# A change to a kernel

A Trainium2 kernel in Tile. Each change is traced through the code before it is run; then its result is given, and at the end why.

## The inputs

From the reference program:

~~~python
D_MODEL = 1024
BATCH = 1
SEQ = 512
DEPTH = 2
N_MIXERS = 4
RMS_EPS = 1e-6
LN_EPS = 1e-5
NEG_INF = -1e30
BIG = 1e9
D_FF = -(-8 * D_MODEL // (3 * 256)) * 256
CONV_WIDTH = 31
NSA_HEAD_DIM = 64
NSA_HEADS = D_MODEL // NSA_HEAD_DIM
NSA_KV_GROUPS = 4
NSA_CMP_BLOCK = 32
NSA_CMP_STRIDE = 16
NSA_SLC_BLOCK = 64
NSA_TOP_N = 16
NSA_LOCAL_BLOCKS = 2
NSA_WINDOW = 512
NSA_Q_CHUNK = 32
NSA_PROJ = NSA_HEADS * NSA_HEAD_DIM + 6 * NSA_KV_GROUPS * NSA_HEAD_DIM + 3 * NSA_HEADS
ROPE_THETA = 500000.0
ROPE_DIMS = NSA_HEAD_DIM // 4
S5_GROUP = 16
S5_STATE = 64
S5_N_GROUPS = D_MODEL // S5_GROUP
POOL_WINDOWS = (2, 4, 8, 16)
POOL_GROUP = D_MODEL // len(POOL_WINDOWS)
kernel_name = 'hybrid_conv_nsa_s5_pool_trunk'
~~~

The reference program's inputs, by name, type and shape:

~~~text
x: float32 [1, 512, 1024]
positions: int32 [512]
norm_mix: float32 [2, 1024]
norm_ffn: float32 [2, 1024]
ffn_w_in: float32 [2, 1024, 5632]
ffn_w_out: float32 [2, 2816, 1024]
conv_w_in: float32 [1, 1024, 2048]
conv_b_in: float32 [1, 2048]
conv_w_dw: float32 [1, 31, 1024]
conv_b_dw: float32 [1, 1024]
conv_ln_g: float32 [1, 1024]
conv_ln_b: float32 [1, 1024]
conv_w_out: float32 [1, 1024, 1024]
nsa_w_in: float32 [1, 1024, 2608]
nsa_q_gain: float32 [1, 64]
nsa_k_gain: float32 [1, 3, 64]
nsa_cmp_pos: float32 [1, 2, 32, 64]
nsa_cmp_w1: float32 [1, 2, 2048, 64]
nsa_cmp_b1: float32 [1, 2, 64]
nsa_cmp_w2: float32 [1, 2, 64, 64]
nsa_w_out: float32 [1, 1024, 1024]
s5_lam_re: float32 [0, 64, 64]
s5_lam_im: float32 [0, 64, 64]
s5_log_step: float32 [0, 64]
s5_b_re: float32 [0, 64, 64, 16]
s5_b_im: float32 [0, 64, 64, 16]
s5_c_re: float32 [0, 64, 16, 64]
s5_c_im: float32 [0, 64, 16, 64]
s5_d: float32 [0, 1024]
s5_w_glu: float32 [0, 1024, 2048]
s5_b_glu: float32 [0, 2048]
pool_w: float32 [0, 4, 256, 256]
pool_scale: float32 [0, 1024]
~~~

## The kernel

This version passes the check below. Parts that the changes do not touch are left out, as marked.

~~~python
import math
from contextlib import ExitStack
import numpy as np
import concourse.bass as bass
import concourse.tile as tile
from concourse import mybir
from concourse._compat import with_exitstack
F32 = mybir.dt.float32
F32R = mybir.dt.float32r
BF16 = mybir.dt.bfloat16
I32 = mybir.dt.int32
AF = mybir.ActivationFunctionType
ALU = mybir.AluOpType
AX = mybir.AxisListType
PSUM = bass.MemoryType.PSUM
P = 128
T = 512
D = 1024
NK = 8
FF = 2816
NF = 22
DH = 64
TAPS = 31
NCMP = 31
NEG = -1e30
RMS_EPS = 1e-6
LN_EPS = 1e-5
SCALE = DH ** -0.5
V_NM0, V_NF0, V_NM1, V_NF1 = 0, 8, 16, 24
V_BA, V_BG, V_BDW, V_LNG, V_LNB = 32, 40, 48, 56, 64
V_QG, V_KG, V_CB = 72, 73, 76
V_INVF, V_SGN = 78, 79
NVEC = 80
C_ID = 0
C_CADD = 128
C_CMUL = C_CADD + 256
NCST = C_CMUL + 128
N_MASK = 0
N_VM = 128
N_SEL = N_VM + 256
N_ST = N_SEL + 64
N_E = N_ST + 12
NNSA = N_E + 768
DVE_CONV = (0, 2, 3)
POOL_CONV = (1,)
PE_CONV = (4, 5, 6, 7)
SHARED = {2: 9, 3: 13}
SHIFTED = (3,)
TAPS_AT = {2: (4, 3), 3: (4, 3), 4: (4, 3), 5: (4, 3), 6: (4, 3), 7: (4, 3)}
LN_ORDER = (0, 1, 2, 3)
BAND_BUFS = 3
SPLIT = {7: 2}
EH = 2
CONV_AT = {4: ("s", "d3"), 6: ("n0",), 7: ("n1", "c4"),
           8: ("w", "c5", "c6", "p", "m0", "m1", "g0", "g1", "n2", "n3", "c7", "m2", "m3", "t", "g2", "g3")}
NLN = len(LN_ORDER)
PH_B = 48
NPH = PH_B + 8 * len(PE_CONV)
WARM0 = 10
WARMS = {"t": 2, "r": 5}
SUM_V = (0, 3)
QV_ORDER = (0, 1, 2, 3, 4, 5, 6, 7, 8, 9)
VW = (304, 256)
NSA_HOOKS = ("", "", "a", "b", "", "", "", "lc")
Q_MID = {0: ("oa", "kz"), 1: ("ob",), 2: ("k0", "k1", "cm", "kr"), 4: ("s2", "qz", "m", "v3"), 5: ("qr",),
         6: ("s3", "v4"), 7: ("n1", "s4", "v5")}
Q_END = {0: ("ka",), 1: ("kc",), 2: ("k2", "k3", "v2"), 3: ("k4", "k5"), 4: ("qa",), 5: ("qc", "o"), 6: ("n0",),
         7: ("p", "p0")}
VHOOKS = (((("s5", "p1"), "z1", (), ("zr", "z2")), ("p4", (), (), ()),
           ("z3", "p5", ("n2", "p6"), ("n3", "p2", "p3", "p7"))),
          (((), (), "S0", "S1"), ("S2", "S3", ("S4", "p8"), "S5"), ((), "S6", "S7", ())))
EVAC_V = ((1, 3), (1, 3))
STK_P = (0,)
ATT = {
    "PE": "f11:2 f01:2 a S00 S01 S03 b C:2 S02 c S12 f00:1 O2:2 O0:2 O1:2 O3:2 S13 S11 S10 f2:1 d f10:1",
    "DVE": "a R13:1 r02:1 R11:1 R10:1 b Ef10:2 L:3 R00 R01 r12:1 Ef01:2 R03 R02 r10:1 c R12 d r00",
    "ACT": "X02:1 Ef00:2 H:3 a Ef2:2 X13:1 X12:1 Ef11:2 b X00 X10:1 X11:1 X01 c X03 d",
    "POOL": "W02:1 a b W12:1 c W10:1 d W00",
}
W_AT = (14, 16)
# ... lines 81 to 92 stand in the diff
UC = NO * P
QU = QCOLS // UC
OUT_SEQ = (1, 4, 2, 3, 5, 6, 7)
OUT_RAW = {1: 0, 4: 1, 7: 3}
OUT_SUMS = ((2, 3, (2,)), (3, 3, (2, 0)), (5, 3, (2, 0, 1)), (6, 0, (2,)))
OUT_NEW = tuple(z[0] for z in OUT_SUMS)
PLAIN = [[(m, f) for m, a, b in z for f in range(a, b)] for z in (
    ((0, 0, 4), (1, 0, 4)), ((2, 0, 4), (0, 4, 6), (1, 4, 6)), ((2, 4, 6), (3, 0, 6)), ((4, 0, 6), (5, 0, 2)),
    ((5, 2, 6), (6, 0, 4)), ((6, 4, 6), (7, 0, 6)))]
PLAIN_AT = {(4, 1): 3, (3, 0): 4, (5, 1): 5}
PAIRS = [range(i, min(i + 2, NO)) for i in range(0, NO, 2)]
def _two_pi_pieces():
    rest, out = 2.0 * math.pi, []
    for _ in range(4):
        e = math.floor(math.log2(rest))
        q = 2.0 ** (e - 4)
        piece = math.floor(rest / q) * q
        out.append(piece)
        rest -= piece
    out.append(float(np.float32(rest)))
    return out
@with_exitstack
def trunk(ctx: ExitStack, tc: tile.TileContext, A, out):
    nc = tc.nc
    cst = ctx.enter_context(tc.tile_pool(name="cst", bufs=1))
    xp = ctx.enter_context(tc.tile_pool(name="xp", bufs=1))
    wp = ctx.enter_context(tc.tile_pool(name="wp", bufs=3))
    tp = ctx.enter_context(tc.tile_pool(name="tp", bufs=2))
    hx = [ExitStack()]
    hps = [hx[0].enter_context(tc.tile_pool(name="hp", bufs=1, reuse_waits="tile"))]
    cnt = [0]
    def nm(s):
        cnt[0] += 1
        return f"{s}_{cnt[0]}"
    units = []
    def add(name, i, cols):
        units.append((A[name][i], cols))
    for i in range(4):
        add("cw_s", i, 512)
    for i in range(14):
        add("cw_in", i, 1024)
    for i in range(4):
        add("cw_os", i, 1024)
    for i in range(4):
        add("cw_o", i, 1024)
    def quarter(l, q, u):
        return A["fw_q"][l * 4 + q][:, UC * u:UC * u + UC], UC
    def add_ffn(l):
        for i in range(4):
            add("fw_s", l * 4 + i, 1024)
        n = 2 * (NREG - 2) + NST
        for i in range(n):
            add("fw_in", l * n + i, 1024)
        for i in range(3):
            add("fw_p", l * len(PLAIN) + i, 1024)
        for z in OUT_SEQ:
            for u in range(QU):
                if z in OUT_RAW:
                    units.append(quarter(l, OUT_RAW[z], u))
                if (z, u) in PLAIN_AT:
                    add("fw_p", l * len(PLAIN) + PLAIN_AT[z, u], 1024)
    add_ffn(0)
    for i in range(4):
        add("nw_s", i, 1024)
    for i in range(4):
        add("nw_k", i, 1024)
    for z in QV_ORDER:
        if z < 8:
            add("nw_q", z, 1024)
        else:
            w = VW[z - 8]
            add(f"nw_v{z - 8}a", 0, 3 * w)
            add(f"nw_v{z - 8}a", 1, 3 * w)
            add(f"nw_v{z - 8}b", 0, 2 * w)
    for i in range(8):
        add("nw_o", i, 1024)
    add_ffn(1)
    raws, raw_dma, split, los = {}, {}, {}, set()
    pin = {}
    def after(a, b):
# ... lines 173 to 186 left out
        t = wp.tile([P, 1024], F32, tag="wr", name=f"wr{i}")
# ... lines 188 to 222 left out
    x = [xp.tile([P, T], F32, tag=f"x{m}", name=f"x{m}") for m in range(NK)]
    for m in range(NK):
# ... lines 225 to 230 left out
    wdw = cb.tile([P, NK * TAPS], F32, name="wdw")
# ... lines 232 to 245 left out
        held(nc.tensor.matmul(ps, wh, xh, start=first, stop=False))
        held(nc.tensor.matmul(ps, wh, xl, start=False, stop=False))
        held(nc.tensor.matmul(ps, wl, xh, start=False, stop=last))
# ... lines 249 to 268 left out
    hh, hl = [None] * NK, [None] * NK
# ... lines 270 to 276 left out
        sq = acc if m == 0 else tp.tile([P, T], F32, tag="sq", name=nm("sq"))
# ... lines 278 to 287 left out
        return tp.tile([P, T], F32, tag="acc", name=nm("acc"), bufs=1)
# ... lines 289 to 305 left out
    def proj_start(pool, tag, xh, xl, hooks=None, pre=None, low_last=False):
# ... lines 307 to 310 left out
        for i in range(4):
            wh, wl = next_w()
            for k2 in range(2):
                k = 2 * i + k2
                if pre and k + 1 < NK:
                    pre(k + 1)
                for m in range(4):
                    c = slice(k2 * T + m * P, k2 * T + (m + 1) * P)
                    if low_last:
                        first, last = k == 0, k == NK - 1
# ... lines 321 to 329 left out
                    mm3(pss[m], wh[:, c], wl[:, c], xh[k], xl[k], k == 0, k == NK - 1)
# ... lines 331 to 337 left out
    def proj_tile(pool, tag, xh=None, xl=None, mid=None, fixed=False):
# ... lines 339 to 341 left out
        for k in range(NK):
            c = slice(k * P, (k + 1) * P)
            if fixed:
# ... lines 345 to 347 left out
                kept(nc.tensor.matmul(ps, wl[:, c], xh[k], start=False, stop=k == NK - 1))
            else:
                mm3(ps, wh[:, c], wl[:, c], xh[k], xl[k], k == 0, k == NK - 1)
# ... lines 351 to 375 left out
    def conv_module():
        acc = new_acc()
        with ExitStack() as cx:
# ... lines 379 to 385 left out
            u = [cp.tile([P, 32 + T], F32, tag=f"u{i}", name=f"u{i}") for i in range(NK)]
            for i in range(NK):
                nc.gpsimd.memset(u[i][:, :32], 0.0)
            vch = [t[:, 32:] for t in u]
            vt = [None] * NK
# ... lines 391 to 397 left out
            for k in range(NK):
# ... lines 399 to 403 left out
                for m in range(2):
                    c = slice(k % 2 * 256 + m * P, k % 2 * 256 + (m + 1) * P)
                    mm3(pend[m], wh[:, c], wl[:, c], hh[k], hl[k], k == 0, k == NK - 1)
                sum_x(k, acc, nc.vector, k in SUM_V)
            held = ct.tile([P, 1], F32, name="held", bufs=1)
            tc.keep_in_program_order(nc.gpsimd.tensor_copy(held, hl[NK - 1][:, :1]))
# ... lines 410 to 614 left out
            def at(i):
                for z in CONV_AT.get(i, ()):
                    if z == "s":
                        ln_shift(LN_ORDER[0])
                    elif z == "p":
                        some_taps(len(taps))
                    elif z[0] == "d":
                        conv_on_v(int(z[1:]))
                    elif z == "t":
                        ln_tok()
                    elif z == "w":
                        sh["w"] = pc.tile([P, T], F32, tag="pc", name="warm")
                    elif z[0] == "n":
                        sh[z] = ln_stat(LN_ORDER[int(z[1:])])
                    elif z[0] == "m":
                        ln_sum(int(z[1:]), sh["n" + z[1:]])
                    elif z[0] == "g":
# ... lines 632 to 635 left out
            for i in range(1, NK):
# ... lines 637 to 651 left out
            glu(NK - 1, *pend)
            after_glu(NK - 1)
# ... lines 654 to 660 left out
            w_hi(18)
            w_lo(18)
            rs, mr = ln_rows()
            px.close()
            po = cx.enter_context(tc.tile_pool(name="po", bufs=6, space=PSUM, reuse_waits="tile"))
            ah, al = [], []
            chain = {sh["end"].ins.engine: sh["end"]}
            def kept(z):
                chain[z.ins.engine] = after(z, chain.get(z.ins.engine))
                return z
            def ln_low(i):
                h_, l_, y = box[i]
                kept(nc.vector.tensor_tensor(l_, y, h_, ALU.subtract))
            def ln_out(i):
                if i in PE_CONV:
                    vch[i] = cp.tile([P, T], F32, tag="c", bufs=4, name=f"c{i}")
                    kept(nc.vector.tensor_tensor(by_phase(vch[i]), vt[i], by_phase(mr), ALU.subtract))
                else:
                    kept(nc.vector.tensor_tensor(vch[i], vch[i], mr, ALU.subtract))
                pin[ALU] = kept(nc.vector.tensor_tensor(vch[i], vch[i], rs, ALU.mult))
                y = ct.tile([P, T], F32, tag="A", bufs=3, name=f"lny{i}")
                if i == 0:
                    box["a"] = [cp.tile([P, NK, T], F32R, tag="bd", bufs=BAND_BUFS, name=f"a{s}") for s in range(2)]
                h_, l_ = (z[:, i, :] for z in box["a"])
                for z in (h_, y):
                    pin[AF] = kept(nc.scalar.activation(z, vch[i], AF.Silu, scale=v(V_LNG + i), bias=v(V_LNB + i)))
                box[i] = h_, l_, y
                ah.append(h_)
                al.append(l_)
                if i:
                    ln_low(i - 1)
                if i == NK - 1:
                    ln_low(i)
            box = {}
            pss = proj_start(po, "po", ah, al, pre=ln_out, low_last=True)
            state["behind"] = None
            pin.clear()
            acc = new_acc()
            follow = dict(chain) | {last["pool"].ins.engine: last["pool"]}
            def table(dt):
                return cp.tile([P, 8, 68], dt, tag="uf", bufs=len(PE_CONV), name=nm("tab")).rearrange(
                    "p a b -> p (a b)")[:, :T]
            tables = list(rope_tables(table, lambda z: after(z, follow[z.ins.engine])))
            for m in range(NK):
                ps = pss[m] if m < 4 else proj_tile(po, "po", ah, al)
                nc.vector.tensor_tensor(x[m], x[m], ps, ALU.add)
                finish_x(m, V_NF0, acc, nc.vector)
                for _ in range(3 if m > 2 else 0):
                    if tables:
                        tables.pop(0)()
            assert not tables
        return acc
    def ffn(acc, gnext, layer):
        gcol = (V_NF0, V_NF1)[layer]
        H = T // 2
        pe = tc.keep_in_program_order
        with ExitStack() as cx:
            fp = cx.enter_context(tc.tile_pool(name="fp", bufs=1, side="right", reuse_waits="tile"))
            ft = cx.enter_context(tc.tile_pool(name="ft", bufs=1, side="right", reuse_waits="tile"))
            pm = cx.enter_context(tc.tile_pool(name="fpm", bufs=6, space=PSUM, reuse_waits="tile"))
            pa = cx.enter_context(tc.tile_pool(name="fpa", bufs=2, space=PSUM, reuse_waits="tile"))
            so = cx.enter_context(tc.tile_pool(name="so", bufs=1, side="right", reuse_waits="tile"))
            sx = ExitStack()
            sb = sx.enter_context(tc.tile_pool(name="sb", bufs=1, side="right", reuse_waits="tile"))
            sw = sx.enter_context(tc.tile_pool(name="sw", bufs=1, side="right", reuse_waits="tile"))
            box = {}
            def norm_1():
                with tc.high_priority(offset=200):
                    box["r"] = norm_a(acc, pa, "pa")
            def norm_2():
                box["R"] = norm_b(box["r"], pa, "pa")
            hold[0] = "pe"
            pss = proj_start(pm, "pm", hh, hl, {FFN_H[0]: norm_1, FFN_H[1]: norm_2})
            hold[0] = False
            R = box["R"]
            ah, al, ys = {}, {}, {}
            def divide(f, pool):
                ah[f] = pool.tile([P, T], F32R, tag=f"ah{f}", name=nm("ah"))
                al[f] = pool.tile([P, T], F32R, tag=f"al{f}", name=nm("al"))
                held(nc.scalar.activation(ah[f], ys[f], AF.Copy))
# ... lines 741 to 749 stand in the diff
                return ys[f]
            def act(f, pG, pU):
                g = ft.tile([P, T], F32, tag="g", name=nm("g"))
                nc.vector.tensor_tensor(g, pG, R, ALU.mult)
                nc.scalar.activation(g, g, AF.Silu)
                y = new_y(f)
                nc.vector.tensor_tensor(y, pU, R, ALU.mult)
                nc.vector.tensor_tensor(y, y, g, ALU.mult)
                if f < EARLY:
                    with tc.high_priority(offset=-60):
                        divide(f, fp)
            bo = []
            def operand(c):
                z, zt = (sw.tile([P, 2 * T], F32, tag="gagb"[c % 2 * 2:][:2] + e, name=nm("z")) for e in "hl")
                for i in range(2):
                    nc.vector.scalar_tensor_tensor(z[:, i * T:(i + 1) * T], x[c + 4 * i], v(gcol + c + 4 * i), R,
                                                   ALU.mult, ALU.mult)
                b11, b12, b21, b22 = (z[:, i * H:(i + 1) * H] for i in range(4))
                nc.vector.tensor_tensor(zt[:, :T].rearrange("p (a b) -> p a b", a=2),
                                        z[:, :T].rearrange("p (a b) -> p a b", a=2),
                                        z.rearrange("p (a b) -> p a b", a=2)[:, :, H:], ALU.subtract)
                nc.vector.tensor_tensor(zt[:, T:T + H], zt[:, :H], b22, ALU.add)
                nc.vector.tensor_tensor(zt[:, T + H:], b21, zt[:, T:T + H], ALU.subtract)
                o_ = sb.tile([P, NB, 2, H], F32R, tag=f"bo{c}", name=nm("bo"))
                h_, l_ = o_[:, :, 0, :], o_[:, :, 1, :]
                nc.scalar.activation(h_[:, 0], b11, AF.Copy, scale=-1.0)
                nc.vector.scalar_tensor_tensor(l_[:, 0], b11, -1.0, h_[:, 0], ALU.mult, ALU.subtract)
                for d, e in ((slice(1, 3), z[:, T:]), (slice(3, NB), zt)):
                    e = e.rearrange("p (a b) -> p a b", b=H)
                    nc.scalar.activation(h_[:, d], e, AF.Copy)
                    nc.vector.tensor_tensor(l_[:, d], e, h_[:, d], ALU.subtract)
                bo.append(o_)
            S, S2, raw, part = {}, {}, {}, {}
            def fw_x(n):
                return A["fw_x"][layer * NST + n]
            def s_load(n):
                if n < NST:
                    raw[n] = sw.tile([P, T], F32, tag="r22", bufs=2, name=nm("r22"))
                    nc.sync.dma_start(raw[n], fw_x(n)[:, :T])
            sums = {}
            def s_base(k, u, eng=None):
                p, q_, _ = OUT_SUMS[k]
                n = "S6" if p == 6 else "S"
                if k == 0 and u < 3:
                    sums[n, u] = so.tile([P, 2 * T], F32, tag="S", bufs=3, name=nm("So"))[:, :UC]
                else:
                    sums[n, u] = fo.tile([P, UC], F32, tag=f"{n}{u}", name=nm("So"))
                pe((eng or nc.sync).dma_start(sums[n, u], quarter(layer, q_, u)[0]))
            def s_more(k, u):
                p, _, qs = OUT_SUMS[k]
                pe(nc.gpsimd.dma_start(sums["S6" if p == 6 else "S", u], quarter(layer, qs[-1], u)[0], accum_op=ALU.add))
            def s_pre(n):
                if n < NST:
                    S[n] = so.tile([P, 2 * T], F32, tag="S", bufs=3, name=nm("S"))
                    pe(nc.gpsimd.dma_start(S[n], fw_x(n)[:, :2 * T]))
                else:
                    s_base(0, n - NST, nc.gpsimd)
            def s_acc(n):
                if n < NST:
                    pe(nc.gpsimd.dma_start(S[n].rearrange("p (a b) -> p a b", a=2),
                                           fw_x(n)[:, None, 2 * T:].to_broadcast([P, 2, T]), accum_op=ALU.add))
                else:
                    s_more(0, n - NST)
            def s_add(n):
                if n < NST:
                    w = raws[u0 + n]
                    t = S2[n] = sw.tile([P, 2 * T], F32, tag="S2", name=nm("S2"))
                    pe(nc.vector.tensor_tensor(t[:, :T], S[n][:, :T], w[:, :T], ALU.add))
                    pe(nc.vector.tensor_tensor(t[:, T:], t[:, :T], w[:, T:2 * T], ALU.add))
            def s_part(n, key, *of):
                h_ = sw.tile([P, len(of) * T], F32R, tag=key + "h", name=nm("sh"))
                l_ = sw.tile([P, len(of) * T], F32R, tag=key + "l", name=nm("sl"))
                for i, z in enumerate(of):
                    c = slice(i * T, (i + 1) * T)
                    pe(nc.scalar.activation(h_[:, c], z, AF.Copy))
                    pe(nc.vector.tensor_tensor(l_[:, c], z, h_[:, c], ALU.subtract))
                part[n, key] = (h_, l_)
            def s_g1(n):
                if n < NST:
                    s_part(n, "ga", S[n][:, :T], S2[n][:, :T])
# ... lines 830 to 851 left out
            def tail(q):
                product(q["a"], part[q["n"], "gc"], 0, 6, False, True)
                def post():
                    y, g = new_y(NREG + q["n"]), q["g"]
# ... lines 856 to 905 left out
            u0 = state["next"] + 2 * (NREG - 2)
# ... lines 907 to 909 left out
            for f in range(2, NREG):
                mids = []
                for z in range(2):
                    mids.append(proj_tile(pm, "pm"))
                    i = 2 * (f - 2) + z
                    if i in OPERAND_AT:
                        with tc.high_priority(offset=-120):
                            operand(OPERAND_AT[i])
                    if i < 2:
                        s_acc(i)
                    if i == 2 * (NREG - 2) - 2:
                        s_add(0)
                    if i == 2 * (NREG - 2) - 1:
# ... lines 923 to 934 left out
            def plain(w, blocks, k0=0):
                wh, wl = w
                for k, (m, f) in enumerate(blocks, k0):
# ... lines 938 to 940 left out
                    mm3(pss[m], wh[:, c], wl[:, c], ah[f], al[f], f == 0, f == EARLY + LATE - 1)
# ... lines 942 to 953 left out
            def half(h, i, t):
                return ys[EARLY + LATE + NO * h + i][:, t * H:(t + 1) * H]
# ... lines 956 to 1007 left out
            def out_add(p, j):
# ... lines 1009 to 1013 left out
                if gnext is None:
                    if p == 5:
                        pe(nc.sync.dma_start(out[m], x[m]))
                    elif p in (6, 7):
                        pe(nc.sync.dma_start(out[m][:, t * H:(t + 1) * H], xs))
                elif p in (5, 7):
# ... lines 1020 to 1039 left out
            for f in range(EARLY, EARLY + LATE):
# ... lines 1041 to 1061 left out
            for n, (p, u) in enumerate(slots):
# ... lines 1063 to 1066 left out
                elif state["next"] < state["end"]:
# ... lines 1068 to 1075 left out
                if p == "P":
                    plain(w, PLAIN[u])
                    behind.extend(lambda m=m: keep_plain(m) for m, f in PLAIN[u] if f == EARLY + LATE - 1)
# ... lines 1079 to 1105 left out
    def nsa(acc, gnext):
# ... lines 1107 to 1512 left out
        def v_mm(hf, wn, pst, k0, n, w, hooks):
            wh, wl = wn
            both = w > 256
            for t in range(4):
                for k in range(k0, k0 + n):
# ... lines 1518 to 1520 left out
                    sp = k == NK - 1 and (both or t % 2 == 1)
# ... lines 1522 to 1527 left out
                ends = hf == 0 and k0 + n == NK
# ... lines 1529 to 1578 left out
        def run(*zs):
            for z in zs:
                if isinstance(z, tuple):
                    run(*z)
                elif z in extra:
# ... lines 1584 to 1721 left out
        def core(work):
# ... lines 1723 to 1729 left out
            for w in range(1, last_w + 1):
                for e, q in ATT.items():
                    for z in q.split():
# ... lines 1733 to 1736 left out
                        elif 0 <= n < N and (n or z[0] not in "SRXrW") and (z != "C" or n % 2 == 0) and (z not in "HL" or n % 2):
# ... lines 1738 to 1769 left out
            def do(e, z, n, fn):
# ... lines 1771 to 1774 left out
                elif z[0] == "S":
                    score_mm(U_(n, int(z[1])), int(z[2]))
                    rings["S"].append([("R" + z[1:], n)])
                elif z[0] in "RXrW":
                    {"R": score_max, "X": score_exp, "r": inverse, "W": weigh}[z[0]](U[n, int(z[1])], int(z[2]))
                elif z[0] == "f":
                    flip(both(n), z)
                    rings["p2"].append([("E" + z, n)])
                elif z[0] == "E":
                    flipped(both(n), z[1:], e)
                    rings[FLIPS[z[1:]][0]].append([(f"O{kc}", n) for _, kc in FLIPS[z[1:]][1:]])
                elif z[0] == "O":
# ... lines 1787 to 1828 left out
        with ExitStack() as sx:
            po = pool(sx, "apo", 8, space=PSUM, **rw)
            acc = new_acc()
            for m in range(NK):
# ... lines 1833 to 1875 left out
def _layout(a):
    f = {k: np.asarray(a[k]) for k in a}
    o = {}
    o["xT"] = f["x"][0].T.reshape(NK, P, T)
# ... lines 1880 to 1901 left out
    bdw = f["conv_b_dw"][0].reshape(NK, 16, 8)
# ... lines 1903 to 1905 left out
    o["wdw"] = wdw.reshape(TAPS, NK, P).transpose(2, 1, 0).reshape(P, NK * TAPS)
# ... lines 1907 to 1919 left out
    def tiles(w):
        n = w.shape[1] // P
        return w.reshape(NK, P, n, P).transpose(2, 1, 0, 3).reshape(n, P, 1024)
# ... lines 1923 to 1932 left out
    for l in range(2):
# ... lines 1934 to 1936 left out
        r = 2 * (NREG - 2)
# ... lines 1938 to 1940 left out
        w = f["ffn_w_out"][l].reshape(NF, P, NK, P)
        fp.extend(np.concatenate([w[f, :, m] for m, f in z], 1)[None] for z in PLAIN)
        for m in range(2):
            for h in range(2):
                z = w[EARLY + LATE + NO * h:EARLY + LATE + NO * (h + 1), :, 4 * m:4 * m + 4]
# ... lines 1946 to 1953 left out
    for hf in range(2):
        z = kv[1 + hf][1] if hf else np.concatenate([kv[1][1], gt], 1)
        z = z.reshape(NK, P, VW[hf]).transpose(1, 0, 2)
# ... lines 1957 to 1967 left out
def kernel(**inputs):
# ... lines 1969 to 1974 left out
    out = nc.dram_tensor("outT", (NK, P, T), F32, kind="ExternalOutput").ap()
# ... lines 1976 to 1980 left out
~~~

## The check

Each version is built for the chip and then run in the instruction-level simulator with its race detector on. The run must end, and the outputs must be finite and agree with the reference within bounds. A version can fail by a data race, a semaphore race, a deadlock, NaN or inf, wrong values, a read of memory that it has not written, or a refusal by the build. The simulator fills memory that was never written with NaN and refuses most reads of bytes that still belong to an earlier tile. Tile gives a tile its slot at its first write; tiles of one tag take their slots in the order in which the code first writes them, while other ready work may be reordered; a deadlock over slots is found when the kernel is built. The race detector takes semaphore waits and drains, with what follows from them, as order. Queue order serves between TensorE's matmuls and transposes, except in the row-tile case below; on another engine it does not order a compute instruction's write after an earlier compute instruction's read, whatever the distance. It also counts as data races, when nothing orders them, two engines on one PSUM bank and 32-partition quadrant, reads included; two matmuls from different row tiles of one tiling mode into one bank and quadrant; and two Pool instructions in which different Q7 cores both read or both write the same 16 partitions, the cores being counted from each operand's start partition. A wait on an engine's compute instruction covers its earlier compute instructions. Most reads of SBUF or PSUM bytes last written under another tensor's name are refused, padding included.

## Change 1, to the kernel above

~~~diff
--- before.py
+++ after.py
@@ -81,12 +81,12 @@
 SQB = 4
 Q2B = 3
 FFN_H = ((1, 1), (3, 0))
-NREG = 5
+NREG = 4
 NST = NF - NREG
 NB = 7
 WIDE = (1, 2, 4, 6)
 EARLY = 4
-OPERAND_AT = {0: 0, 2: 1, 3: 2, 4: 3}
+OPERAND_AT = {0: 0, 1: 1, 2: 2, 3: 3}
 LATE = 2
 NO = (NF - EARLY - LATE) // 2
 QCOLS = 4 * NO * P
@@ -741,9 +741,9 @@
                 held(nc.vector.tensor_tensor(al[f], ys[f], ah[f], ALU.subtract))
             def new_y(f):
                 k = f - NREG
-                if f < EARLY or f == NREG - 1 or k >= 2 * NK:
+                if f < EARLY or f == NREG - 1 or k == 2 * NK:
                     ys[f] = tp.tile([P, T], F32, tag="sq", name=nm("y"))
-                elif k < 0 and f < NREG - 1:
+                elif k > 2 * NK or k < 0 and f < NREG - 1:
                     ys[f] = fp.tile([P, T], F32, tag=f"y{f}", name=nm("y"))
                 else:
                     ys[f] = hps[0].tile([P, T], F32, tag=f"h{'hl'[k // NK]}{k % NK}", name=nm("y"))
~~~

### Trace

1. Hunks, in order.
 - `NREG = 5` becomes 4. `NST = NF - NREG` goes from 17 to 18, so it touches the `fw_in` and `fw_x` counts, `u0`, the loop `range(2, NREG)` and the y placement.
 - `OPERAND_AT` becomes `{0: 0, 1: 1, 2: 2, 3: 3}`. It touches the `gah/gal/gbh/gbl` and `bo0..3` tiles of pools `sw` and `sb`.
 - `new_y`: `k >= 2 * NK` becomes `k == 2 * NK`, and `k > 2 * NK` goes to an `fp` tile of tag `y{f}`. It touches tags `sq`, `hh*`, `hl*` and `y21`.

2. Do the weight units still line up? `n = 2 * (NREG - 2) + NST` is 2*2+18 = 22 (was 23) in `add_ffn`. The loop takes 4 tiles (f=2,3), and 18 remain for n=0..17. `u0 = state["next"] + 2 * (NREG - 2)` names the fifth unit. In `_layout`, `r = 2 * (NREG - 2)` follows the constant; the packing lines and the declarations in `kernel` are left out. The printed counts agree.

3. Do all operands get built? i = 2*(f-2)+z runs 0,1 for f=2 and 2,3 for f=3. The new keys 0..3 are all reached, so `bo` is appended in order c=0,1,2,3. The old key 4 would have been skipped, and the hunk removes it.

4. Is `s_add(0)` too early? It fires at i = 2*(NREG-2)-2 = 2, where three of the four regular units are consumed; it reads `raws[u0]`, the fifth unit. Before, it fired at i=4, with five of six consumed, and read the seventh. The look-ahead is one unconsumed unit in both. `s_acc(0)` and `s_acc(1)` run at i=0,1, before it, on the tiles of `s_pre`. The `S[0]` read therefore follows its accumulate in program order, and Tile supplies the semaphore.

5. Can operand tiles and Strassen parts block each other? c=0 and c=2 use `gah/gal`, c=1 and c=3 `gbh/gbl`, each 4 KiB with one slot. `operand(3)` stands before the i==3 branch in the same iteration, so by tag order its tiles are first written before later `gb` parts. Its instructions read only `x`, `v`, `R` and its own tiles; nothing there waits for a later part. The lowered priority (`offset=-120`) shifts time, not tag order. No cycle follows.

6. Where does each y go? f=0..3: `sq`, by `f < EARLY`; f=3 is also `NREG - 1`. f=4: k=0, `hh0`. f=5: `hh1`. f=12: k=8, `hl0`. f=19: k=15, `hl7`. f=20: k=16, `sq`. f=21: k=17, `fp` tag `y21`. Without the added branch `'hl'[17//8]` would index 2, out of the string; the first two conditions catch k=16 and k=17, so this index is not formed.

7. Is `hh0` overwritten while projections read it? The first Strassen tail, for f=4, comes after `proj_tile` for f=3, the last printed reader of `hh` in this phase. `operand` reads `x`, not `hh`. The new tile of tag `hh0` waits for the release of the old, which depends on all its accessors.

8. Does `sq` (bufs=2) deadlock? Before, y4 sat in `sq` until its late `divide`, and y21 took the other slot. Now y4 is in `hh0` and only y20 lives long in `sq`. The other slot stays for `finish_x`'s squares, as with y21. Putting y21 there too would have held both slots; the `fp` branch prevents it. For the `h` tags, each now holds an f one lower, and `hh1` holds late operand y5 instead of half operand y6. The exact out-phase order is left out, but the printed indices lengthen no h-tag chain.

9. Are consumers intact? `half` reads `ys[6 + 8*h + i]`, f=6..21, with NO=8 unchanged; all are written through `new_y`, y21 by its tail. The `PLAIN` lists name f=0..5, divided by `act` for 0..3 and by the late loop for 4,5. Shapes are all [128,512] F32, so each slice `[:, t * H:(t + 1) * H]` stays legal.

10. Space: `y21` adds 512*4 = 2048 bytes per partition in `fp`; no printed tile shrinks. The Trainium skill's SBUF page gives about 208 KiB usable, but `cst`, the weight halves and `fo` are partly left out, so the total cannot be formed.

11. Values: f=4 moves from three-product direct form to the reduced-product form already used for f=5..21. Hi/lo splitting is retained, so one more block should add little error.

12. Weighing: no printed line gives a certain fault. The riskiest new access is y21 in `fp`, written by the last tail and read by `half`; `fp` is opened before `sx` and spans the whole of `ffn`, which closes it. The remaining doubts are space and hidden slot schedules. The forecast is a pass.

Verdict before the run: it passes the check (chance of passing: 71 in 100).

### Result

The version passed the check.

## Why change 1 passed

A near version deadlocked:

~~~text
DeadlockException: Deadlock detected!
Tile wr69_5578 (needed by I-5579, InstDMACopy from kernel.py::188) is waiting for a slot of tag 'wr' of pool 'wp' (bufs=3); all of that tag's slots are held by wr66_4919, wr67_5124, wr68_5339.
Tile sq_603_5380 (needed by I-5381, InstActivation from kernel.py::281) is waiting for a slot of tag 'sq' of pool 'tp' (bufs=2); all of that tag's slots are held by y_512_4419, y_520_4507.
If the tiles on a line above must be live at the same time, raise bufs= for their tag or give some of them another tag.
  line 1976, in kernel: with tile.TileContext(nc, schedule_with_timeline_sim=True) as tc:
~~~

From that version to this one:

~~~diff
--- before.py
+++ after.py
@@ -742,7 +742,7 @@
             def new_y(f):
                 k = f - NREG
-                if f < EARLY or f == NREG - 1 or k >= 2 * NK:
+                if f < EARLY or f == NREG - 1 or k == 2 * NK:
                     ys[f] = tp.tile([P, T], F32, tag="sq", name=nm("y"))
-                elif k < 0 and f < NREG - 1:
+                elif k > 2 * NK or k < 0 and f < NREG - 1:
                     ys[f] = fp.tile([P, T], F32, tag=f"y{f}", name=nm("y"))
                 else:
~~~

The `sq` tag of pool `tp` has two slots, as `name="tp", bufs=2` and the message both say. It could have broken most easily there.

With `NREG = 4`, k is `f - NREG`, so f=20 gives k=16 and f=21 gives k=17. The near version's `k >= 2 * NK` sends both y tiles to `sq`. Both are read late, through `half`, so they hold both slots. The message shows this: `sq_603_5380`, written by an InstActivation, waits while `y_512_4419` and `y_520_4507` hold the tag. These are likely y20 and y21. The squares tile comes from `tp.tile([P, T], F32, tag="sq", name=nm("sq"))`. `wr69_5578` waiting behind three held `wr` slots is likely the weight stream stopped by the same cycle.

In the passing version `k == 2 * NK` keeps only y20 in `sq`, and `k > 2 * NK` gives y21 its own tag `y21` in `fp`. One `sq` slot stays free for the squares.

The rule comes from the message: a tile waiting for a slot whose holders cannot be released first is a deadlock. Tile finds it while building, so no program would reach a chip.

The trace in hindsight. Step 8 decided it: "Putting y21 there too would have held both slots". The near run confirms this.

Recounted: 2*2+18 = 22 units against 2*3+17 = 23, f=20 at k=16, f=21 at k=17, NO = 8, and y21 at 2048 bytes.

Several steps rested on left-out lines: the packing in step 2, the out-phase order in step 8 and the space total in step 10. Step 5's absence of a cycle with the Strassen parts also rested partly on the unprinted body of the i==3 branch. The pass settles these for the build and the simulator; it measures no slack in space. Step 12 named y21 in `fp` as the riskiest access, while the scarce resource was the pair of `sq` slots.

To carry over. When a constant that chooses tiles' tags by index changes, list which long-lived tiles now share each tag, and check that a slot remains for the short-lived tiles of that tag that must be written before those are released.
